# A change to a kernel

A Trainium2 kernel in Tile. Each change is traced through the code before it is run; then its result is given, and at the end why.

## The inputs

From the reference program:

~~~python
D_MODEL = 1024
BATCH = 1
SEQ = 256
DEPTH = 1
MOBA_HEADS = 8
MOBA_HEAD_DIM = 64
MOBA_WIDTH = MOBA_HEADS * MOBA_HEAD_DIM
MOBA_ROT_DIM = MOBA_HEAD_DIM // 4
MOBA_BLOCK = 256
MOBA_TOPK = 3
MOBA_Q_CHUNK = 128
MLA_HEADS = 8
MLA_NOPE = 64
MLA_ROPE = 32
MLA_V = 64
MLA_Q_LORA = 384
MLA_KV_LORA = 256
MLA_WIDTH = MLA_HEADS * MLA_V
MLA_Q_BLOCK = 128
ROPE_THETA = 500000.0
D_FF = 4 * D_MODEL
EPS = 1e-6
IN_WIDTH = 3 * MOBA_WIDTH + MLA_Q_LORA + MLA_KV_LORA + MLA_ROPE + 2 * D_MODEL
D_MIX = D_MODEL
D_A = D_MIX // 2
D_B = D_MIX - D_A
A_GROUPS = 8
A_GROUP_DIM = D_A // A_GROUPS
CHUNK = 128
B_HEADS = 8
HEAD_DIM = D_B // B_HEADS
DILATED_BRANCHES = ((128, 1), (512, 4), (2048, 16))
ROPE_THETA_2 = 10000.0
D_IN = 2 * D_A + 3 * D_B
N_KEYS = 128
N_EXPERTS = N_KEYS * N_KEYS
PEER_HEADS = 8
PEER_TOPK = 16
D_KEY = 256
PEER_TOKEN_BLOCK = 128
_drawn_inputs = setup_inputs
def setup_inputs(seed=0):
    out = dict(first_inputs(seed))
    for name, value in second_inputs(seed + 1).items():
        if name != "x":
            out[name + "_2"] = value
    return out
def setup_inputs(seed=0):
    import zlib
    import numpy as np
    out = dict(_drawn_inputs(seed))
    spreads = {}
    factors = {'b_gate': 8.0,
     'norm1_g_2': 3.334,
     'ln_v_g_2': 18.437,
     'ln_v_b_2': 17.411,
     'b_spatial_2': 18.636,
     'out_norm_a_g_2': 20.526,
     'out_norm_b_g_2': 18.256,
     'norm2_g_2': 14.881,
     'final_norm_g_2': 8.361}
    for name, (base, spread) in spreads.items():
        noise = np.random.default_rng([zlib.crc32(name.encode()), seed]).standard_normal(out[name].shape)
        drawn = base * np.exp(spread * noise) if base else spread * noise
        out[name] = __import__('jax').numpy.asarray(drawn.astype(out[name].dtype))
    for name, factor in factors.items():
        out[name] = (out[name] * factor).astype(out[name].dtype)
    return out
~~~

## The kernel

This version passes the check below. Parts that the changes do not touch are left out, as marked.

~~~python
from contextlib import ExitStack
import numpy as np
import concourse.bass as bass
import concourse.tile as tile
from concourse import mybir
from concourse._compat import with_exitstack
F32 = mybir.dt.float32
F32R = mybir.dt.float32r
I32 = mybir.dt.int32
U32 = mybir.dt.uint32
AF = mybir.ActivationFunctionType
OP = mybir.AluOpType
AX = mybir.AxisListType
PSUM = bass.MemoryType.PSUM
DRAM = bass.MemoryType.DRAM
P = 128
S = 256
TB = 2
D = 1024
KB = 8
EPS = 1e-6
NEG = -1.0e30
LOW = -3.0e38
NE = 16384
# ... lines 25 to 31 stand in the diff
C_R2 = C_DIL + 512
C_FREQ = C_R2 + 128
C_I50 = C_FREQ + 24
C_TOK = C_I50 + 50
C_N = C_TOK + 2
STAIR = [(0, 0, 1, 16), (16, 1, 1, 8), (24, 2, 1, 5), (29, 3, 1, 4), (33, 4, 1, 3), (36, 5, 3, 2), (42, 8, 8, 1)]
NCAND = 50
W1_BLOCKS = [(1536, 384), (1920, 288), (0, 512), (512, 512), (1024, 512)]
def constants():
    c = np.zeros((P, C_N), np.float32)
    q = np.arange(P)[:, None]
    k = np.arange(P)[None, :]
    c[:, C_CAUS + 128:C_CAUS + 256] = np.where(k <= q, 0.0, NEG)
    for tb in range(TB):
        i = tb * P + np.arange(P)[:, None]
# ... lines 47 to 50 left out
    for tb in range(TB):
# ... lines 52 to 59 left out
    c[:, C_TOK + 1] = P + np.arange(P)
    return c
@with_exitstack
def block_kernel(ctx: ExitStack, tc: tile.TileContext, a, out, dbg=None):
    nc = tc.nc
    vec, act, pe, pool = nc.vector, nc.scalar, nc.tensor, nc.gpsimd
    const = ctx.enter_context(tc.tile_pool(name="const", bufs=1))
    ring = ctx.enter_context(tc.tile_pool(name="ring", bufs=1))
    small = ctx.enter_context(tc.tile_pool(name="small", bufs=4))
    hp = ctx.enter_context(tc.tile_pool(name="hp", bufs=1))
    ps = ctx.enter_context(tc.tile_pool(name="ps", bufs=1, space=PSUM))
    dram = ctx.enter_context(tc.tile_pool(name="dram", bufs=1, space=DRAM))
    xres = dram.tile([P, TB, D], F32, name="xres")
    gd = dram.tile([NE * S, 1], F32, name="gd")
    def dump(name, t):
# ... lines 75 to 96 stand in the diff
        return got
# ... lines 98 to 104 stand in the diff
        if line[0]:
# ... lines 106 to 111 stand in the diff
        matmul(p, xl, yh, False, last)
    def split(p, h, l):
        act.activation(h, p, AF.Copy)
        vec.tensor_tensor(l, p, h.bitcast(F32), op=OP.subtract)
    def acc(shape):
        return ps.tile(shape, F32, name="acc", bufs=4)
    def mid(shape):
        return ps.tile(shape, F32, name="mid", bufs=2)
    def tps(shape):
        return ps.tile(shape, F32, name="tps", bufs=2)
    def rsqrt(s0, s1=0.0):
        x, x2, y, t, z = (small.tile([P, 1], F32, name=f"rs_{n}") for n in ("x", "x2", "y", "t", "z"))
        c = 0.375 * 0.375
        vec.tensor_scalar(x, s0, EPS, s1, op0=OP.add, op1=OP.add)
        vec.tensor_scalar(y.bitcast(I32), x.bitcast(I32), -0.5, float(0x5F3759DF), op0=OP.mult, op1=OP.add)
        vec.tensor_scalar(t, y, x, y, op0=OP.mult, op1=OP.mult)
        vec.tensor_scalar(t, t, -10.0 / 3.0, t, op0=OP.add, op1=OP.mult)
        vec.tensor_scalar(y, t, 5.0, y, op0=OP.add, op1=OP.mult)
        vec.tensor_scalar(x2, x, c, None, op0=OP.mult)
        vec.tensor_scalar(t, y, x2, y, op0=OP.mult, op1=OP.mult)
        vec.tensor_scalar(z, y, c, None, op0=OP.mult)
        vec.tensor_scalar(t, t, -10.0 / 3.0, t, op0=OP.add, op1=OP.mult)
        vec.tensor_scalar(z, t, 5.0, z, op0=OP.add, op1=OP.mult)
        return z
    def rstd(srcs, junk, n):
        s = small.tile([P, 2], F32, name="ssq")
        for i, src in enumerate(srcs):
            act.activation(junk[:, i * 512:i * 512 + src.shape[1]], src, AF.Square, scale=float(n) ** -0.5,
                           accum_out=s[:, i:i + 1])
        return rsqrt(s[:, 0:1], s[:, 1:2] if len(srcs) > 1 else 0.0)
    def parts(pl=hp):
        return (pl.tile([P, TB, KB, P], F32R, name="hh"), pl.tile([P, TB, KB, P], F32R, name="hl"))
    def gain_row(pl, name, n, tag="gain"):
        g = pl.tile([P, n], F32, name=tag, bufs=2 if tag == "gain" else 1)
        ap = a[name]
        act.dma_start(out=g[:, :n], in_=bass.AP(tensor=ap.tensor, offset=ap.offset, ap=[[0, P], [1, n]]))
        return g[:, :n]
    def transpose_split(src, nk, dsth, dstl):
        for k0 in range(0, nk, 4):
# ... lines 151 to 167 stand in the diff
            vec.scalar_tensor_tensor(y[:, c], pp[b], r, gain[:, c], op0=OP.mult, op1=OP.mult)
            vec.tensor_tensor(x[:, c], x[:, c], y[:, c], op=OP.add)
    def project(xh, xl, nk, blocks):
        for _ in projecting(xh, xl, nk, blocks):
            pass
    def projecting(xh, xl, nk, blocks, step=1):
        got = []
        for name, u0, units, w, emit in blocks:
            ws = []
            for n, pieces in enumerate(units):
                for (h, l), c in zip(weights(name, u0 + n, pieces), pieces):
                    ws += [(h[:, j:j + w], l[:, j:j + w]) for j in range(0, c, w)]
            got.append((ws, w, emit))
        for tb in range(TB):
            for ws, w, emit in got:
                p = acc([P, 512])
# ... lines 184 to 189 stand in the diff
    def rows_product(xh, xl, name, done):
        ws = [w for u in range(4) for w in weights(name, u)]
        for tb in range(TB):
            pp = [acc([P, 512]) for b in range(2)]
            for k in range(KB):
# ... lines 195 to 200 stand in the diff
            pass
    def stations(name, u, xh, xl, tile_, done):
        w = weights(name, u)
        p = tile_([P, 2, S])
        for n in range(2):
            for k in range(KB):
# ... lines 207 to 212 stand in the diff
    def rope(dst, src, cos, sin, nh, half, wk):
        c = cos.unsqueeze(1).to_broadcast([P, nh, half])
        s = sin.unsqueeze(1).to_broadcast([P, nh, half])
        x1, x2 = src[:, :, :half], src[:, :, half:]
        for d, y1, y2, op in ((dst[:, :, :half], x1, x2, OP.subtract), (dst[:, :, half:], x2, x1, OP.add)):
            t = wk.tile([P, 2, 8, 32], F32, name="rope_t", bufs=2)
            ta, tb_ = t[:, 0, :nh, :half], t[:, 1, :nh, :half]
            vec.tensor_tensor(ta, y1, c, op=OP.mult)
            vec.tensor_tensor(tb_, y2, s, op=OP.mult)
            vec.tensor_tensor(d, ta, tb_, op=op)
    def attention(wk, heads, masks, causal, filler):
        keys = [P if causal and tb == 0 else S for tb in range(TB)]
        cols = [slice(tb * keys[0], tb * keys[0] + keys[tb]) for tb in range(TB)]
        blocks = [(0, 0), (0, 1), (1, 1)] if causal else [(0, 0), (0, 1), (1, 0), (1, 1)]
        sm, po = {}, {}
        def scores_(i):
            q, k, v, scale, done = heads[i]
# ... lines 230 to 232 left out
            r = small.tile([P, TB], F32, name="at_r")
            for tb in range(TB):
                matmul(p[:, cols[tb]], q[:, tb, :], k[:, :keys[tb] // P, :], True, True)
            for tb in range(TB):
                vec.tensor_tensor_reduce(s[:, cols[tb]], p[:, cols[tb]], masks[tb], 1.0, LOW, op0=OP.add, op1=OP.max,
                                         accum_out=m[:, tb:tb + 1])
            vec.tensor_scalar(m, m, -scale, None, op0=OP.mult)
            for tb in range(TB):
                act.activation(s[:, cols[tb]], s[:, cols[tb]], AF.Exp, bias=m[:, tb:tb + 1], scale=scale,
                               accum_out=r[:, tb:tb + 1])
            vec.reciprocal(r, r)
            for tb in range(TB):
                vec.tensor_scalar(s[:, cols[tb]], s[:, cols[tb]], r[:, tb:tb + 1], None, op0=OP.mult)
        def turned(i):
            s = sm[i]
# ... lines 248 to 254 stand in the diff
            q, k, v, scale, done = heads[i]
            if i % 2 == 0:
                po[0] = acc([P, S])
            o, st = po[0][64 * (i % 2):64 * (i % 2) + 64], sm.pop(i)
            matmul(o, v(0), st[:, 0:2, :], True, False)
            if causal:
                matmul(o[:, P:], v(1), st[:, 2, :], False, True)
            else:
# ... lines 263 to 269 stand in the diff
            next(filler, None)
            turned(i)
            if i + 2 < len(heads):
# ... lines 273 to 288 stand in the diff
        c = float(np.sqrt(2.0 / np.pi))
        y = wk.tile([P, 512], F32, name="at_s", bufs=3)
        x = wk.tile([P, 4, P], F32, name="at_t", bufs=2).rearrange("p a b -> p (a b)")
        act.activation(y, p, AF.Square)
        act.activation(x, p, AF.Copy)
        vec.tensor_scalar(y, y, 0.044715, 1.0, op0=OP.mult, op1=OP.add)
        vec.tensor_tensor(y, y, x, op=OP.mult)
        act.activation(y, y, AF.Tanh, scale=c)
        vec.tensor_scalar(y, y, 0.5, 0.5, op0=OP.mult, op1=OP.add)
        vec.tensor_tensor(dst, y, x, op=OP.mult)
    p1 = ExitStack()
    xp = p1.enter_context(tc.tile_pool(name="xp", bufs=1))
    x = [xp.tile([P, D], F32, name=f"x{tb}") for tb in range(TB)]
    nc.sync.dma_start(out=x[0], in_=a["x"][0])
    g_pre = gain_row(xp, "g_pre_mix", D)
    ident = const.tile([P, P], F32, name="ident")
    act.dma_start(out=ident, in_=a["ident"])
    nc.sync.dma_start(out=x[1], in_=a["x"][1])
    b1 = ExitStack()
    wk = b1.enter_context(tc.tile_pool(name="wk1", bufs=1))
    b1b = ExitStack()
# ... lines 310 to 316 stand in the diff
    act.dma_start(out=tok, in_=a["consts"][:, C_I50:])
    post = const.tile([P, TB], I32, name="post")
    act.dma_start(out=post, in_=a["positions"])
    bgate = const.tile([P, 16], F32, name="bgate")
    act.dma_start(out=bgate, in_=a["b_gate"])
    gq = gain_row(wk, "g_q_norm", 384, tag="gq")
    gkv = gain_row(wk, "g_kv_norm", 256, tag="gkv")
    cqh = wkb.tile([P, TB, 4, P], F32R, name="oah")
    cql = wkb.tile([P, TB, 4, P], F32R, name="oal")
    ckh = wkb.tile([P, TB, 4, P], F32R, name="obh")
    ckl = wkb.tile([P, TB, 4, P], F32R, name="obl")
    krr = [wk.tile([P, 1, 32], F32, name=f"krr{tb}") for tb in range(TB)]
    qaT = wk.tile([P, TB, 4, P], F32, name="qaT")
    kaT = wk.tile([P, TB, 4, P], F32, name="kaT")
    va = wk.tile([P, TB, 512], F32, name="va")
    qbT = wk.tile([P, TB, 8, P], F32, name="qbT")
    kbT = wk.tile([P, TB, 8, P], F32, name="kbT")
    vb = wk.tile([P, TB, 512], F32, name="vb")
    def cnat(p):
        c = wk.tile([P, 512], F32, name="cnat", bufs=2)
        if p is not None:
            act.activation(c[:, :p.shape[1]], p, AF.Copy)
# ... lines 339 to 349 stand in the diff
            rope(c.rearrange("p (h d) -> p h d", h=8)[:, :, :16], p.rearrange("p (h d) -> p h d", h=8)[:, :, :16],
                 rcos[:, tb, 0:8], rsin[:, tb, 0:8], 8, 8, wk)
            heads_T(c, 4, P, dst[:, tb])
        return emit
    def emit_va(tb, p):
        act.activation(va[:, tb, :], p, AF.Copy)
    def emit_uq(b):
        def emit(tb, p):
            c = cnat(p)
            rope(c[:, :384].rearrange("p (h d) -> p h d", h=4)[:, :, 64:],
                 p.rearrange("p (h d) -> p h d", h=4)[:, :, 64:], rcos[:, tb, 8:24], rsin[:, tb, 8:24], 4, 16, wk)
            heads_T(c[:, :384], 4, 96, qbT[:, tb, 4 * b:4 * b + 4, :])
        return emit
    def emit_ukv(b):
        def emit(tb, p):
# ... lines 365 to 367 left out
            act.activation(cv[:, :, :64], pv[:, :, :64], AF.Copy)
# ... lines 369 to 372 left out
    whole = [(1024, 1024)] * 2
    project(hh, hl, KB, [(f"w_in_n{W1_BLOCKS[0][0]}", 0, [(768, 768)] * 2, 384, emit_cq)])
# ... lines 375 to 382 left out
    for tb in range(TB):
        vec.tensor_scalar(ang[:, tb, :], cst[:, C_FREQ:C_FREQ + 24], posf[:, tb:tb + 1], None, op0=OP.mult)
    vec.tensor_scalar(trn, ang, float(1.0 / (2.0 * np.pi)), 12582912.0, op0=OP.mult, op1=OP.add)
    vec.tensor_scalar(trn, trn, -12582912.0, None, op0=OP.add)
    rest = 2.0 * np.pi
    for bits in (8, 9, 9, 24):
# ... lines 389 to 391 left out
        vec.scalar_tensor_tensor(ang, trn, -c, ang, op0=OP.mult, op1=OP.add)
# ... lines 393 to 395 left out
    act.activation(rcos, ang, AF.Sin, scale=-1.0, bias=hpi)
    vec.tensor_scalar(bgate, bgate, 0.5, None, op0=OP.mult)
    project(hh, hl, KB, [(f"w_in_n{W1_BLOCKS[1][0]}", 0, [(576, 576)] * 2, 288, emit_ckv)])
    for b, emit in ((2, emit_rot(qaT)), (3, emit_rot(kaT)), (4, emit_va)):
        project(hh, hl, KB, [(f"w_in_n{W1_BLOCKS[b][0]}", 0, whole, 512, emit)])
    for b in range(2):
        project(ckh, ckl, 2, [("w_ukv", b, [(1024,)], 512, emit_ukv(b))])
        project(cqh, cql, 3, [("w_uq", b, [(768, 384)], 384, emit_uq(b))])
# ... lines 404 to 408 left out
    gates = wkb.tile([P, 16, S], F32, name="gates")
    def out_parts(oh, ol):
        def done(n, p):
            split(p.rearrange("p (b t) -> p b t", b=TB), oh[:, :, n, :], ol[:, :, n, :])
        return done
    def gate_done(u, p):
        for n in range(2):
            act.activation(gates[:, 2 * u + n, :], p[:, n, :], AF.Tanh, scale=0.5, bias=bgate[:, 2 * u + n:2 * u + n + 1])
    def gating():
        for u in range(8):
            yield from stations("w_gate", u, hh, hl, acc, gate_done)
    def whole_head(t):
        return lambda h: t[:96, :, h, :]
    attention(wk, [head(pair(qaT), pair(kaT), va, h, 0.125, out_parts(oah, oal)) for h in range(8)]
              + [head(whole_head(qbT), whole_head(kbT), vb, h, 96.0 ** -0.5, out_parts(obh, obl)) for h in range(8)],
# ... lines 424 to 430 stand in the diff
        for n in range(2):
            n8 = 2 * u + n
            pp = [mid([P, S]), mid([P, S])]
            for p, oh, ol, base in ((pp[0], oah, oal, 0), (pp[1], obh, obl, 4)):
                for k in range(4):
                    h, l = (w[:, (base + k) * P:(base + k + 1) * P] for w in ws[n])
                    mm3(p, h, l, oh[:, :, k, :], ol[:, :, k, :], k == 0, k == 3)
            ma = wkb.tile([P, S], F32, name="ma", bufs=2)
            mb = wkb.tile([P, S], F32, name="mb", bufs=2)
            vec.scalar_tensor_tensor(ma, gates[:, n8, :], 1.0, pp[0], op0=OP.add, op1=OP.mult)
            vec.scalar_tensor_tensor(mb, gates[:, 8 + n8, :], 1.0, pp[1], op0=OP.add, op1=OP.mult)
            vec.tensor_tensor(ma, ma, mb, op=OP.add)
            mv = ma.rearrange("p (b t) -> p b t", b=TB)
            act.activation(mh[:, :, n8, :], mv, AF.Copy, scale=0.5)
            vec.scalar_tensor_tensor(ml[:, :, n8, :], mv, 0.5, mh[:, :, n8, :].bitcast(F32), op0=OP.mult, op1=OP.subtract)
    b1b.close()
    b1b = ExitStack()
    wk = b1b.enter_context(tc.tile_pool(name="wkm", bufs=1, side="right", reuse_waits="tile"))
    hh, hl = parts(wk)
    gpm = gain_row(wk, "g_post_mix", D)
# ... lines 451 to 459 stand in the diff
    NZ = 32
    gz = gd.rearrange("(n p f) o -> n p (f o)", p=P, n=NZ)
    zero = wk.tile([P, NE * S // (P * NZ)], F32, name="zero")
    vec.memset(zero, 0.0)
    def zeros(n0, n1):
        for n in range(n0, n1):
            after(last_raw[0], nc.sync.dma_start(out=gz[n], in_=zero))
    mf = {}
    def up_done(u, p):
        r = wk.tile([P, 2, S], F32, name="mr", bufs=2)
        act.activation(r, p, AF.Relu)
        vec.tensor_tensor(r, r, r, op=OP.mult)
        mf[u] = (wk.tile([P, 2, S], F32R, name="mfh", bufs=5), wk.tile([P, 2, S], F32R, name="mfl", bufs=5))
        split(r, *mf[u])
    def down(us, pp, done=None):
        ws = {u: weights("w_down", u) for u in us}
        for tt in ([[0], [1]] if len(us) > 1 else [[0, 1]]):
            for u in us:
                for n in range(2):
                    for tb in tt:
                        t = slice(tb * P, (tb + 1) * P)
                        for b in range(2):
# ... lines 482 to 493 stand in the diff
            t = slice(tb * P, (tb + 1) * P)
# ... lines 495 to 505 stand in the diff
    LAST = 4
    for u in range(16):
        if u >= 3 and u + 1 < 16:
            station("w_up", u - 3, hh, hl, mid, lambda v, p: up_done(v + 4, p))
        zeros(2 * u, 2 * u + 2)
        if pp is None:
            pp = [[acc([P, 512]) for b in range(2)] for tb in range(TB)]
        if u < 16 - LAST:
# ... lines 514 to 520 stand in the diff
    wk = b2.enter_context(tc.tile_pool(name="wk2", bufs=1, side="right", reuse_waits="tile"))
    qT = wk.tile([P, TB, 4, P], F32, name="qT")
    kT = wk.tile([P, TB, 4, P], F32, name="kT")
    vd = wk.tile([P, TB, 512], F32, name="vd")
    ua = wk.tile([P, TB, 512], F32, name="ua")
    vn = wk.tile([P, TB, 512], F32, name="vn")
    wsp = wk.tile([P, 8, P], F32, name="wsp")
    act.dma_start(out=wsp, in_=a["w_spatial"])
    bsp = const.tile([P, 8], F32, name="bsp")
    act.dma_start(out=bsp, in_=a["b_spatial"])
    skey = const.tile([P, 2, P], F32, name="skey")
    act.dma_start(out=skey, in_=a["sub_keys"])
    lng = gain_row(wk, "ln_v_g", 512, tag="lng")
    lnb = gain_row(wk, "ln_v_b", 512, tag="lnb")
    ong = gain_row(wk, "out_norm_g", 512, tag="ong")
    ong_t = wk.tile([P, 4], F32, name="ong_t")
    act.dma_start(out=ong_t, in_=a["out_norm_gt"])
    ones2 = wk.tile([P, 2], F32, name="ones2")
    vec.memset(ones2, 1.0)
    gn2 = gain_row(xp, "norm2_g", D)
    def emit_rot2(dst):
        def emit(tb, p):
# ... lines 543 to 546 left out
            heads_T(c, 4, P, dst[:, tb])
        return emit
    def emit_vd(tb, p):
        act.activation(vd[:, tb, :], p, AF.Copy)
    def emit_ua(tb, p):
        gelu(ua[:, tb, :], p, wk)
    def emit_v(tb, p):
# ... lines 554 to 559 left out
        r = rsqrt(mv[:, 1:2])
        vec.tensor_scalar(c, c, mv[:, 0:1], r, op0=OP.subtract, op1=OP.mult)
        vec.tensor_tensor(c, c, lng, op=OP.mult)
        vec.tensor_tensor(vn[:, tb, :], c, lnb, op=OP.add)
    mxh, mxl = parts(wk)
    xnh, xnl = parts()
    project(hh, hl, KB, [("w_in_2", 4, whole, 512, emit_rot2(qT)), ("w_in_2", 6, whole, 512, emit_rot2(kT))])
    project(hh, hl, KB, [("w_in_2", 8, whole, 512, emit_vd)])
    ssq = wk.tile([P, 2, TB], F32, name="mix_ssq")
    sq = wk.tile([P, 4, S], F32, name="mix_sq")
    def dilated(n, p):
        act.activation(sq[:, n, :], p, AF.Square)
        pv = p.rearrange("p (b t) -> p b t", b=TB)
        h, l = mxh[:, :, 4 + n, :], mxl[:, :, 4 + n, :]
        act.activation(h, pv, AF.Copy, scale=ong_t[:, n:n + 1])
        vec.scalar_tensor_tensor(l, pv, ong_t[:, n:n + 1], h.bitcast(F32), op0=OP.mult, op1=OP.subtract)
    def gated():
        for u, emit in ((2, emit_v), (0, emit_ua)):
# ... lines 578 to 622 stand in the diff
    HG = 2
    turns = [None]
    def turn_of(i):
        if turns[0] is not None:
            after(turns[0], i)
    def best16(vals, idx, src, n, first=False):
        w = pq.tile([P, P], F32, name="tk_w", bufs=2)
        i = vec.max(vals[:, 0:8], src)
        if first:
            turn_of(i)
        vec.max_index(idx[:, 0:8], vals[:, 0:8], src)
# ... lines 634 to 644 stand in the diff
    def rank(h, tb):
        if (h // HG, tb) not in halves:
            halves[h // HG, tb] = (pq.tile([P, HG, 2, 16], F32, name=f"hv{h // HG}{tb}"),
                                   pq.tile([P, HG, 2, 16], U32, name=f"hi{h // HG}{tb}"))
        hv, hi = halves[h // HG, tb]
        s = ranked.pop((h, tb))
# ... lines 651 to 673 stand in the diff
        turn_of(vec.tensor_scalar(hf[:, :, 0, :], hi[:, :, 0, :], 128.0, None, op0=OP.mult))
        turn_of(vec.tensor_copy(hf[:, :, 1, :], hi[:, :, 1, :]))
        cand = pq.tile([P, HG, NCAND], F32, name="cand")
        ecand = pq.tile([P, HG, NCAND], F32, name="ecand")
        for dst, src in ((cand, hv), (ecand, hf)):
            for o, i0, r, c in STAIR:
                turn_of(vec.tensor_tensor(dst[:, :, o:o + r * c].rearrange("p h (r c) -> p h r c", c=c),
                                          src[:, :, 0, i0:i0 + r].unsqueeze(3).to_broadcast([P, HG, r, c]),
                                          src[:, :, 1, 0:c].unsqueeze(2).to_broadcast([P, HG, r, c]), op=OP.add))
            yield
        sc = pq.tile([P, HG, 16], F32, name="sc16")
        pos = pq.tile([P, HG, 16], U32, name="pos")
        posf = pq.tile([P, HG, 16], F32, name="posf")
        ef = pq.tile([P, HG, 16], F32, name="ef")
        i50 = tok[:, :NCAND]
        for h in range(HG):
            best16(sc[:, h, :], pos[:, h, :], cand[:, h, :], NCAND)
            yield
        vec.tensor_copy(posf, pos)
        for h in range(HG):
            for k in range(16):
                junk = pq.tile([P, NCAND], F32, name="ejunk", bufs=3)
                vec.scalar_tensor_tensor(junk, i50, posf[:, h, k:k + 1], ecand[:, h, :], op0=OP.is_equal,
                                         op1=OP.mult, accum_out=ef[:, h, k:k + 1])
                if k % 8 == 7:
                    yield
        lin = pq.tile([P, HG, 16], U32, name="lin", bufs=8)
        turns[0] = vec.tensor_scalar(lin, ef, float(S), tok[:, NCAND + tb:NCAND + tb + 1], op0=OP.mult, op1=OP.add)
        gw = pq.tile([P, HG, 16], F32, name="gw", bufs=8)
        vec.tensor_tensor(gw, sc, sc[:, :, 0:1].to_broadcast([P, HG, 16]), op=OP.subtract)
        act.activation(gw, gw, AF.Exp)
        gs = pq.tile([P, HG], F32, name="gs")
        vec.tensor_reduce(gs, gw, axis=AX.X, op=OP.add)
        vec.reciprocal(gs, gs)
        vec.tensor_tensor(gw, gw, gs.unsqueeze(2).to_broadcast([P, HG, 16]), op=OP.mult)
        halves[g, tb] = (lin, gw)
        yield
    waiting = [[]]
    def scatter(h, tb):
        if waiting:
            waiting[0].append((h, tb))
            return
        lin, gw = halves[h // HG, tb]
        for k in range(16):
            d = pool.indirect_dma_start(
                out=gd, out_offset=bass.IndirectOffsetOnAxis(ap=lin[:, h % HG, k:k + 1], axis=0),
                in_=gw[:, h % HG, k:k + 1], in_offset=None, compute_op=OP.add)
            for other, o in scattered:
                if other == (h, tb) or other[1] != tb:
                    tc.declare_no_dep(d.ins, o.ins, reason="other rows of the table")
            after(pool_split[0], d)
            scattered.append(((h, tb), d))
# ... lines 726 to 734 stand in the diff
                if tb:
                    scatter(g * HG + 1, 0)
                    scatter(g * HG + 1, 1)
                for h, t in list(ranked)[:2]:
                    rank(h, t)
# ... lines 740 to 759 stand in the diff
        act.activation(acts[u], p, AF.Gelu_apprx_tanh)
    def u_unit(u):
        station("expert_u", u, xnh, xnl, mid, u_done)
    NU = NCHUNK // 2
    for u in range(NACT):
        u_unit(u)
        for _ in range(2):
            next(later, None)
    for _ in later:
        pass
    pqs.close()
    pv = ctx.enter_context(tc.tile_pool(name="pv", bufs=1, reuse_waits="tile"))
    gtab = {}
    po = [[acc([P, 512]) for b in range(2)] for tb in range(TB)]
    def v_units(us, done=None):
        ws, wt = {}, {}
        for u in us:
# ... lines 777 to 780 left out
            w = acts.pop(u)
            d = vec.tensor_tensor(w, w, gtab[u // 2][:, 2 * (u % 2):2 * (u % 2) + 2, :], op=OP.mult)
            after(last_split[0], d)
            wt[u] = (pv.tile([P, 2, S], F32R, name="ah", bufs=2), pv.tile([P, 2, S], F32R, name="al", bufs=2))
            split(w, *wt[u])
            ws[u] = weights("expert_v", u)
        for tt in ([[0], [1]] if len(us) > 1 else [[0, 1]]):
            for u in us:
                for n in range(2):
                    for tb in tt:
                        t = slice(tb * P, (tb + 1) * P)
                        for b in range(2):
                            c = slice(b * 512, (b + 1) * 512)
                            mm3(po[tb][b], wt[u][0][:, n, t], wt[u][1][:, n, t], ws[u][n][0][:, c], ws[u][n][1][:, c],
                                u + n == 0, u == NU - 1 and n == 1)
            if done:
                done(tt[0])
    fin = []
    def finish(tb):
        if not fin:
            y = hp.tile([P, TB, D], F32, name="hh")
            z = hp.tile([P, TB, D], F32, name="hl")
            pool.dma_start(out=y, in_=xres)
            ap = a["final_norm_g"]
            pool.dma_start(out=z[:, 1, :], in_=bass.AP(tensor=ap.tensor, offset=ap.offset, ap=[[0, P], [1, D]]))
            fin.extend([y, z])
        y, z, gfin = fin[0][:, tb, :], fin[1][:, 0, :], fin[1][:, 1, :]
        for b in range(2):
            c = slice(b * 512, (b + 1) * 512)
            vec.tensor_tensor(y[:, c], y[:, c], po[tb][b], op=OP.add)
        r = rstd([y[:, :512], y[:, 512:]], z, D)
        for b in range(2):
            c = slice(b * 512, (b + 1) * 512)
# ... lines 814 to 820 left out
def _cols(w, blocks, group):
# ... lines 822 to 824 left out
    for n0, n in blocks:
        for g in range(0, k, group):
            us.append(r[g:g + group, :, n0:n0 + n].transpose(1, 0, 2).reshape(P, group * n))
# ... lines 828 to 834 left out
def layout(i):
    i = {k: np.asarray(v) for k, v in i.items()}
    a = {"consts": constants(), "ident": np.eye(P, dtype=np.float32)}
    a["x"] = i["x"].reshape(TB, P, D)
# ... lines 839 to 861 left out
    a["w_out_2"] = _rows(i["w_out_2"][0])
    a["w_query_n"] = _cols(i["w_query_2"][0], [(0, 512), (512, 512)], 4)
    a["w_query"] = _station(i["w_query_2"][0][:, 1024:])
    u = i["expert_u_2"][0].reshape(NCHUNK // 2, 2, P, KB, P)
# ... lines 866 to 868 left out
def kernel(**inputs):
# ... lines 870 to 876 left out
    out = nc.dram_tensor("out_0_dram", (S, D), F32, kind="ExternalOutput").ap()
# ... lines 878 to 880 left out
    return r.results[0]["out_0_dram"].reshape(1, S, D)
~~~

## The check

Each version is built for the chip and then run in the instruction-level simulator with its race detector on. The run must end, and the outputs must be finite and agree with the reference within bounds. A version can fail by a data race, a semaphore race, a deadlock, NaN or inf, wrong values, a read of memory that it has not written, or a refusal by the build. The simulator fills memory that was never written with NaN and refuses most reads of bytes that still belong to an earlier tile. Tile gives a tile its slot at its first write; tiles of one tag take their slots in the order in which the code first writes them, while other ready work may be reordered; a deadlock over slots is found when the kernel is built.

## Change 1, to the kernel above

~~~diff
--- before.py
+++ after.py
@@ -25,7 +25,7 @@
 NCHUNK = NE // P
 NACT = 52
 NSC = 8
-QSTEPS = (11, 13, 6)
+QSTEPS = (13, 6)
 UCOLS = 2048
 C_CAUS = 0
 C_DIL = C_CAUS + 256
@@ -75,22 +75,21 @@
         if dbg and name in dbg:
             for tb in range(TB):
                 act.dma_start(out=dbg[name][:, tb, :], in_=t[tb])
-    extra, last_raw, last_split = [], [None], [None]
-    turn = [0, 0]
+    cycle, last_raw, last_split = [ring], [None], [None]
+    count = [0, 0]
     helpers = [[vec, vec, pool]]
     def weights(name, u, pieces=(1024, 1024)):
         raw = ring.tile([P, UCOLS], F32, name="raw", bufs=3)
         last_raw[0] = nc.sync.dma_start(out=raw[:, :sum(pieces)], in_=a[name][u])
-        turn[0] += 1
-        pl = (extra + [ring])[turn[0] % (1 + len(extra))]
+        count[0] += 1
+        pl = cycle[count[0] % len(cycle)]
         got, c0 = [], 0
         for n in pieces:
-            b = 2 if extra[1:] and pl is extra[1] else 4
-            h = pl.tile([P, 1024], F32R, name="wh", bufs=b)
-            l = pl.tile([P, 1024], F32R, name="wl", bufs=b)
+            h = pl.tile([P, 1024], F32R, name="wh", bufs=2 * cycle.count(pl) if len(cycle) > 1 else 4)
+            l = pl.tile([P, 1024], F32R, name="wl", bufs=2 * cycle.count(pl) if len(cycle) > 1 else 4)
             act.activation(h[:, :n], raw[:, c0:c0 + n], AF.Copy)
-            turn[1] += 1
-            eng = helpers[0][turn[1] % len(helpers[0])]
+            count[1] += 1
+            eng = helpers[0][count[1] % len(helpers[0])]
             last_split[0] = eng.tensor_tensor(l[:, :n], raw[:, c0:c0 + n], h[:, :n].bitcast(F32), op=OP.subtract)
             got.append((h, l))
             c0 += n
@@ -98,7 +97,8 @@
     def after(first, second):
         tc.add_manual_dep(second.ins, first.ins.name, mybir.DependencyInfo(
             mybir.DependencyClass.NoSync, mybir.DependencyReason.DATA), reason="issue order")
-    line = [False, None]
+    line = [True, None]
+    late = []
     def matmul(p, x, y, start, stop):
         in_line(pe.matmul(p, x, y, start=start, stop=stop))
     def in_line(i):
@@ -106,6 +106,20 @@
             if line[1] is not None:
                 after(line[1], i)
             line[1] = i
+    def turn(out, src):
+        in_line(pe.transpose(out, src, ident))
+    def defer(n, f):
+        late.append([n, f])
+    def tick(n=1):
+        for e in late:
+            e[0] -= n
+        due = [e for e in late if e[0] <= 0]
+        late[:] = [e for e in late if e[0] > 0]
+        for e in reversed(due):
+            e[1]()
+    def settle():
+        while late:
+            tick(100)
     def mm3(p, xh, xl, yh, yl, first, last):
         matmul(p, xh, yh, first, False)
         matmul(p, xh, yl, False, False)
@@ -151,17 +165,17 @@
             n = min(4, nk - k0)
             p = tps([P, 4, P])
             for k in range(n):
-                pe.transpose(p[:, k, :], src[:, (k0 + k) * P:(k0 + k + 1) * P], ident)
+                turn(p[:, k, :], src[:, (k0 + k) * P:(k0 + k + 1) * P])
             split(p[:, :n, :], dsth[:, k0:k0 + n, :], dstl[:, k0:k0 + n, :])
-    def norm_parts(wk, src, n, gain, dsth, dstl):
-        y = wk.tile([P, D], F32, name="ny", bufs=2)
+    def norm_parts(wk, src, n, gain, dsth, dstl, wait):
+        y = xp.tile([P, D], F32, name="ny", bufs=2)
         r = rstd([src[:, c:min(c + 512, n)] for c in range(0, n, 512)], y, n)
         for c in range(0, n, 512):
             e = min(c + 512, n)
             vec.scalar_tensor_tensor(y[:, c:e], src[:, c:e], r, gain[:, c:e], op0=OP.mult, op1=OP.mult)
-            transpose_split(y[:, c:e], (e - c) // P, dsth[:, c // P:e // P, :], dstl[:, c // P:e // P, :])
+        defer(wait, lambda: transpose_split(y[:, :n], n // P, dsth, dstl))
     def residual(wk, x, pp, gain):
-        y = wk.tile([P, D], F32, name="ny", bufs=2)
+        y = xp.tile([P, D], F32, name="ny", bufs=2)
         r = rstd(pp, y, D)
         for b in range(2):
             c = slice(b * 512, (b + 1) * 512)
@@ -184,6 +198,7 @@
                 for k in range(nk):
                     mm3(p[:, :w], xh[:, tb, k, :], xl[:, tb, k, :], *ws[k], k == 0, k == nk - 1)
                     if k == nk - 1:
+                        tick()
                         emit(tb, p[:, :w])
                     if k % step == step - 1:
                         yield
@@ -195,6 +210,7 @@
                 for b in range(2):
                     c = slice(b * 512, (b + 1) * 512)
                     mm3(pp[b], xh[:, tb, k, :], xl[:, tb, k, :], ws[k][0][:, c], ws[k][1][:, c], k == 0, k == KB - 1)
+            tick()
             done(tb, pp)
     def station(*args):
         for _ in stations(*args):
@@ -207,6 +223,7 @@
                 h, l = (y[:, k * P:(k + 1) * P] for y in w[n])
                 mm3(p[:, n, :], h, l, xh[:, :, k, :], xl[:, :, k, :], k == 0, k == KB - 1)
                 if n == 1 and k == KB - 1:
+                    tick()
                     done(u, p)
                 if k % 4 == 3:
                     yield
@@ -248,7 +265,7 @@
             t = tps([P, 4, P])
             for n, (kt, tb) in enumerate(blocks):
                 c = cols[tb].start + kt * P
-                in_line(pe.transpose(t[:, n, :], s[:, c:c + P], ident))
+                turn(t[:, n, :], s[:, c:c + P])
             sm[i] = wk.tile([P, 4, P], F32, name="at_t", bufs=2)
             act.activation(sm[i][:, :len(blocks), :], t[:, :len(blocks), :], AF.Copy)
         def values(i):
@@ -263,7 +280,7 @@
                 matmul(o, v(1), st[:, 2:4, :], False, True)
             if i % 2:
                 done(po[0])
-        line[:] = [True, None]
+        settle()
         scores_(0)
         scores_(1)
         for i in range(len(heads)):
@@ -273,16 +290,17 @@
                 scores_(i + 2)
             next(filler, None)
             values(i)
-        line[0] = False
         for _ in filler:
             pass
     def head(qT, kT, v, h, scale, done):
         return (qT(h), kT(h), lambda kt: v[:, kt, h * 64:(h + 1) * 64], scale, lambda p: done(h // 2, p))
     def heads_T(src, nblk, width, dst):
-        p = tps([P, 4, P])
-        for b in range(nblk):
-            pe.transpose(p[:width, b, :], src[:, b * width:(b + 1) * width], ident)
-        act.activation(dst[:width], p[:width, :nblk, :], AF.Copy)
+        def f():
+            p = tps([P, 4, P])
+            for b in range(nblk):
+                turn(p[:width, b, :], src[:, b * width:(b + 1) * width])
+            act.activation(dst[:width], p[:width, :nblk, :], AF.Copy)
+        defer(1, f)
     def pair(t):
         return lambda h: t[64 * (h % 2):64 * (h % 2) + 64, :, h // 2, :]
     def gelu(dst, p, wk):
@@ -310,7 +328,8 @@
     wkb = b1b.enter_context(tc.tile_pool(name="wk1b", bufs=1, side="right"))
     hh, hl = parts()
     for tb in range(TB):
-        norm_parts(wk, x[tb], D, g_pre, hh[:, tb], hl[:, tb])
+        norm_parts(wk, x[tb], D, g_pre, hh[:, tb], hl[:, tb], 1 + tb)
+    tick()
     cst = xp.tile([P, C_I50], F32, name="cst")
     act.dma_start(out=cst, in_=a["consts"][:, :C_I50])
     tok = const.tile([P, C_N - C_I50], F32, name="tok")
@@ -339,11 +358,11 @@
         return c
     def emit_cq(tb, p):
         c = cnat(p)
-        norm_parts(wk, c[:, :384], 384, gq, cqh[:, tb], cql[:, tb])
+        norm_parts(wk, c[:, :384], 384, gq, cqh[:, tb], cql[:, tb], 2)
     def emit_ckv(tb, p):
         c = cnat(p)
         rope(krr[tb], c[:, 256:288].rearrange("p (h d) -> p h d", h=1), rcos[:, tb, 8:24], rsin[:, tb, 8:24], 1, 16, wk)
-        norm_parts(wk, c[:, :256], 256, gkv, ckh[:, tb], ckl[:, tb])
+        norm_parts(wk, c[:, :256], 256, gkv, ckh[:, tb], ckl[:, tb], 2)
     def emit_rot(dst):
         def emit(tb, p):
             c = cnat(p)
@@ -424,7 +443,8 @@
               caus, True, gating())
     b1.close()
     b1 = ExitStack()
-    extra.append(b1.enter_context(tc.tile_pool(name="wkx", bufs=1, reuse_waits="tile")))
+    wkx = b1.enter_context(tc.tile_pool(name="wkx", bufs=1, reuse_waits="tile"))
+    cycle[:] = [ring, wkx] * 2
     mh, ml = parts()
     for u in range(4):
         ws = weights("w_branch", u)
@@ -451,9 +471,9 @@
     gpr = gain_row(wk, "g_pre_mlp", D)
     def mixed(tb, pp):
         residual(wk, x[tb], pp, gpm)
-        norm_parts(wk, x[tb], D, gpr, hh[:, tb], hl[:, tb])
+        norm_parts(wk, x[tb], D, gpr, hh[:, tb], hl[:, tb], 1 + tb)
     rows_product(mh, ml, "w_out", mixed)
-    extra.append(wk)
+    cycle[:] = [ring, wkx, ring, wkx, wk]
     dump("x1", x)
     gpo = gain_row(xp, "g_post_mlp", D)
     g_n1 = gain_row(xp, "norm1_g", D)
@@ -482,12 +502,13 @@
                             c = slice(b * 512, (b + 1) * 512)
                             mm3(pp[tb][b], mf[u][0][:, n, t], mf[u][1][:, n, t], ws[u][n][0][:, c], ws[u][n][1][:, c],
                                 u + n == 0, u == 15 and n == 1)
+            tick()
             if done:
                 done(tt[0], pp[tt[0]])
     hn, hnl = parts()
     def mlp_done(tb, pp):
         residual(wk, x[tb], pp, gpo)
-        norm_parts(wk, x[tb], D, g_n1, hn[:, tb], hnl[:, tb])
+        norm_parts(wk, x[tb], D, g_n1, hn[:, tb], hnl[:, tb], 1 + tb)
     def up_first(b):
         mf[2 * b], mf[2 * b + 1] = ([wk.tile([P, 2, S], F32R, name=n, bufs=5) for n in ("mfh", "mfl")] for _ in range(2))
         def emit(tb, p):
@@ -495,11 +516,13 @@
             r = wk.tile([P, 2, S], F32, name="mr", bufs=2).rearrange("p a b -> p (a b)")
             act.activation(r, p, AF.Relu)
             vec.tensor_tensor(r, r, r, op=OP.mult)
-            q = tps([P, 4, P])
-            for k in range(4):
-                pe.transpose(q[:, k, :], r[:, k * P:(k + 1) * P], ident)
-            for n in range(2):
-                split(q[:, 2 * n:2 * n + 2, :], mf[2 * b + n][0][:, :, t], mf[2 * b + n][1][:, :, t])
+            def f():
+                q = tps([P, 4, P])
+                for k in range(4):
+                    turn(q[:, k, :], r[:, k * P:(k + 1) * P])
+                for n in range(2):
+                    split(q[:, 2 * n:2 * n + 2, :], mf[2 * b + n][0][:, :, t], mf[2 * b + n][1][:, :, t])
+            defer(1, f)
         return emit
     project(hh, hl, KB, [("w_up_n", 2 * b, whole, 512, up_first(b)) for b in range(2)])
     pp = None
@@ -514,7 +537,7 @@
             down([u], pp)
     down(range(16 - LAST, 16), pp, mlp_done)
     dump("x2", x)
-    extra.pop()
+    cycle[:] = [ring, wkx] * 2
     b1b.close()
     hh, hl = hn, hnl
     b2 = ExitStack()
@@ -578,45 +601,43 @@
             yield from projecting(hh, hl, KB, [("w_in_2", u, whole, 512, emit)], 2)
     attention(wk, [head(pair(qT), pair(kT), vd, h, 0.125, dilated) for h in range(8)],
               [cst[:, C_DIL + tb * S:C_DIL + (tb + 1) * S] for tb in range(TB)], False, gated())
+    ws = [w for u in range(4) for w in weights("w_out_2", u)]
+    ys = []
     for tb in range(TB):
         p = acc([P, 8, 64])
         for gi in range(8):
-            pe.matmul(p[:, gi, :], wsp[:, gi, :], vn[:, tb, gi * 64:(gi + 1) * 64], start=True, stop=True)
+            matmul(p[:, gi, :], wsp[:, gi, :], vn[:, tb, gi * 64:(gi + 1) * 64], True, True)
         o = wk.tile([P, 512], F32, name="onat", bufs=2)
         vec.tensor_tensor(o.rearrange("p (g c) -> p g c", g=8), p, bsp.unsqueeze(2).to_broadcast([P, 8, 64]), op=OP.add)
         vec.tensor_tensor(o, o, ua[:, tb, :], op=OP.mult)
-        y = wk.tile([P, D], F32, name="ny", bufs=2)[:, :512]
-        act.activation(y, o, AF.Square, scale=512.0 ** -0.5, accum_out=ssq[:, 0, tb:tb + 1])
-        y = wk.tile([P, D], F32, name="ny", bufs=2)[:, :512]
-        vec.tensor_tensor(y, o, ong, op=OP.mult)
-        transpose_split(y, 4, mxh[:, tb, 0:4, :], mxl[:, tb, 0:4, :])
-    def mixer_tail():
-        p = tps([P, TB, 2])
-        for tb in range(TB):
-            for n in range(4):
-                pe.matmul(p[:, tb, :], sq[:, n, tb * P:(tb + 1) * P], ones2, start=n == 0, stop=n == 3)
-        vec.tensor_scalar(ssq[:, 1, :], p[:, :, 0], 1.0 / 512.0, None, op0=OP.mult)
-        ra = [rsqrt(ssq[:, 0, tb:tb + 1]) for tb in range(TB)]
-        rb = [rsqrt(ssq[:, 1, tb:tb + 1]) for tb in range(TB)]
-        ws = [w for u in range(4) for w in weights("w_out_2", u)]
-        for tb in range(TB):
-            for b in range(2):
-                c = slice(b * 512, (b + 1) * 512)
-                for first, r in ((4, rb), (0, ra)):
-                    p = acc([P, 512])
-                    for k in range(first, first + 4):
-                        mm3(p, mxh[:, tb, k, :], mxl[:, tb, k, :], ws[k][0][:, c], ws[k][1][:, c], k == first,
-                            k == first + 3)
-                    vec.scalar_tensor_tensor(x[tb][:, c], p, r[tb], x[tb][:, c], op0=OP.mult, op1=OP.add)
-            act.dma_start(out=xres[:, tb, :], in_=x[tb])
-            norm_parts(wk, x[tb], D, gn2, xnh[:, tb], xnl[:, tb])
-    mixer_tail()
+        y = xp.tile([P, D], F32, name="ny", bufs=2)
+        act.activation(y[:, 512:], o, AF.Square, scale=512.0 ** -0.5, accum_out=ssq[:, 0, tb:tb + 1])
+        vec.tensor_tensor(y[:, :512], o, ong, op=OP.mult)
+        ys.append(y)
+    p = tps([P, TB, 2])
+    for tb in range(TB):
+        for n in range(4):
+            matmul(p[:, tb, :], sq[:, n, tb * P:(tb + 1) * P], ones2, n == 0, n == 3)
+    vec.tensor_scalar(ssq[:, 1, :], p[:, :, 0], 1.0 / 512.0, None, op0=OP.mult)
+    rb = [rsqrt(ssq[:, 1, tb:tb + 1]) for tb in range(TB)]
+    ra = [rsqrt(ssq[:, 0, tb:tb + 1]) for tb in range(TB)]
+    def mixed_half(tb, first, r):
+        for b in range(2):
+            c = slice(b * 512, (b + 1) * 512)
+            p = acc([P, 512])
+            for k in range(first, first + 4):
+                mm3(p, mxh[:, tb, k, :], mxl[:, tb, k, :], ws[k][0][:, c], ws[k][1][:, c], k == first, k == first + 3)
+            vec.scalar_tensor_tensor(x[tb][:, c], p, r[tb], x[tb][:, c], op0=OP.mult, op1=OP.add)
+    for tb in range(TB):
+        mixed_half(tb, 4, rb)
+        transpose_split(ys[tb][:, :512], 4, mxh[:, tb, 0:4, :], mxl[:, tb, 0:4, :])
+    for tb in range(TB):
+        mixed_half(tb, 0, ra)
+        tick()
+        act.dma_start(out=xres[:, tb, :], in_=x[tb])
+        norm_parts(wk, x[tb], D, gn2, xnh[:, tb], xnl[:, tb], 1 + tb)
     dump("x3", x)
-    extra.clear()
     b2.close()
-    b1.close()
-    p1.close()
-    pk = ctx.enter_context(tc.tile_pool(name="pk", bufs=1, reuse_waits="tile"))
     pqs = ExitStack()
     pq = pqs.enter_context(tc.tile_pool(name="pq", bufs=1, side="right", reuse_waits="tile"))
     scattered = []
@@ -634,11 +655,11 @@
         vec.match_replace(w[:, :n], vals[:, 0:8], src, LOW)
         vec.max(vals[:, 8:16], w[:, :n])
         return vec.max_index(idx[:, 8:16], vals[:, 8:16], w[:, :n])
-    halves, ranked = {}, {}
+    halves, ranked, done = {}, {}, set()
     def scores(h, tb, q):
         p = tps([P, 2, P])
         for n in range(2):
-            pe.matmul(p[:, n, :], q[:, n, :], skey[:, n, :], start=True, stop=True)
+            matmul(p[:, n, :], q[:, n, :], skey[:, n, :], True, True)
         s = pq.tile([P, 2, P], F32, name="sc", bufs=NSC)
         act.activation(s, p, AF.Copy)
         ranked[h, tb] = s
@@ -651,23 +672,24 @@
         for n in range(2):
             i = best16(hv[:, h % HG, n, :], hi[:, h % HG, n, :], s[:, n, :], P, True)
         turns[0] = i
+        done.add((h, tb))
     def query_first(b):
         def emit(tb, p):
             y = pq.tile([P, 512], F32, name="qn", bufs=1)
             act.activation(y, p, AF.Copy)
-            t = tps([P, 4, P])
-            for k in range(4):
-                pe.transpose(t[:, k, :], y[:, k * P:(k + 1) * P], ident)
-            q = pq.tile([P, 4, P], F32, name="q", bufs=2)
-            act.activation(q, t, AF.Copy)
-            for n in range(2):
-                scores(2 * b + n, tb, q[:, 2 * n:2 * n + 2, :])
+            def f():
+                t = tps([P, 4, P])
+                for k in range(4):
+                    turn(t[:, k, :], y[:, k * P:(k + 1) * P])
+                q = pq.tile([P, 4, P], F32, name="q", bufs=2)
+                act.activation(q, t, AF.Copy)
+                defer(1, lambda: [scores(2 * b + n, tb, q[:, 2 * n:2 * n + 2, :]) for n in range(2)])
+            defer(1, f)
         return emit
     def query_done(u, p):
         q = pq.tile([P, 2, S], F32, name="q", bufs=2)
         act.activation(q, p, AF.Copy)
-        for tb in range(TB):
-            scores(u + 4, tb, q[:, :, tb * P:(tb + 1) * P])
+        defer(1, lambda: [scores(u + 4, tb, q[:, :, tb * P:(tb + 1) * P]) for tb in range(TB)])
     def pairs(g, tb):
         hv, hi = halves[g, tb]
         hf = pq.tile([P, HG, 2, 16], F32, name="hf")
@@ -726,9 +748,11 @@
     def routing():
         for g in range(4):
             for tb in range(TB):
-                for h in range(HG):
-                    if (g * HG + h, tb) in ranked:
-                        rank(g * HG + h, tb)
+                for h in range(g * HG, (g + 1) * HG):
+                    while h < 8 and (h, tb) not in ranked and (h, tb) not in done:
+                        yield
+                    if (h, tb) in ranked:
+                        rank(h, tb)
                         yield
                 yield from pairs(g, tb)
                 scatter(g * HG, tb)
@@ -740,20 +764,22 @@
                     yield
     helpers[0] = [pool]
     later = routing()
-    project(xnh, xnl, KB, [("w_query_n", 0, whole, 512, query_first(0))])
+    project(xnh, xnl, KB, [("w_query_n", 2 * b, whole, 512, query_first(b)) for b in range(2)])
     for _ in range(QSTEPS[0]):
-        next(later)
-    project(xnh, xnl, KB, [("w_query_n", 2, whole, 512, query_first(1))])
-    for _ in range(QSTEPS[1]):
         next(later)
     for u in range(4):
         station("w_query", u, xnh, xnl, mid, query_done)
-        for _ in range(QSTEPS[2]):
+        for _ in range(QSTEPS[1]):
             next(later)
     pool_split = last_split[:]
     for h, tb in waiting.pop():
         scatter(h, tb)
     helpers[0] = [vec]
+    settle()
+    cycle[:] = [ring]
+    b1.close()
+    p1.close()
+    pk = ctx.enter_context(tc.tile_pool(name="pk", bufs=1, reuse_waits="tile"))
     acts = {}
     def u_done(u, p):
         acts[u] = pk.tile([P, 2, S], F32, name="acts", bufs=NACT)
~~~

### Trace

1. The diff, hunk by hunk.
- `QSTEPS` becomes (13, 6).
- `weights`: a pool list `cycle` replaces `extra`, and the `wh`/`wl` `bufs` come from `cycle.count(pl)`.
- `line = [True, None]`: every PE instruction sent through `matmul` or `turn` is chained from the start.
- New `turn`, `defer`, `tick`, `settle`.
- `norm_parts`, `heads_T`, `up_first`, `query_first`, `query_done` postpone PE work. `ny` moves to `xp`.
- `tick()` is added in `projecting`, `rows_product`, `stations`, `down`.
- `attention` calls `settle()`.
- `cycle` is reassigned where `extra` was appended to and popped; `extra.clear()` goes, and `cycle[:] = [ring]` stands later, before `b1.close()`.
- The mixer tail is rewritten around `mixed_half`.
- `scores` goes through `matmul`; `done` and a waiting loop enter `routing`.
- Both query projections become one call. `b1`, `p1` close and `pk` opens later.

2. Slots of `wh`/`wl`. `cycle=[ring]` gives 4. `[ring, wkx] * 2` gives 2*2 = 4 each. `[ring, wkx, ring, wkx, wk]` gives 4, 4 and 2. Each pool's tag thus keeps one `bufs` value throughout. Largest holdings: `w_out`, `w_out_2`, the paired `w_in_2`, `w_up_n` and `w_query_n` calls, and the last `down`, each 4 units of 2 tiles. Alternating over two pools places 2 units (4 tiles) in each. Any 4 consecutive places of the five-cycle use ring at most twice, wkx twice and wk once (2 tiles). All fit. The merged query call fits only while `wkx` is open, and `b1.close()` now stands after it.

3. First norms: is `hh[:, 1]` written before it is read? Defers are 1 and 2; the explicit `tick()` runs tb 0 and leaves tb 1 at 1. `project` of block 0 ends tb 0 at k = 7, calls `tick()`, and tb 1 is transposed before its matmuls. Then `emit_cq` defers 2 each: the two `ckv` ticks run cq0 and cq1, and the `qaT` ticks run ckv0 and ckv1. `ckh` is read in `w_ukv`, later. Closed.

4. `ny`, two slots. Order: x0, x1, cq0, cq1, ckv0, ckv1. cq0 needs x0's transposes (run by the explicit tick). cq1 needs x1's (run at the first project's tb 0). ckv0 is written right after the tick that runs cq0, and ckv1 after cq1. In `mixed`, the residual and norm of tb 0 take both slots; the tick before `done(1, pp)` runs the first norm's transposes, so both are free again. `mlp_done` repeats this. No first write precedes in code the last read of its slot's former tile.

5. One-tick defers on `cnat`. `heads_T` reads `c` at the next tick, which stands before the next `emit`, so two slots suffice. Its closure binds `src, nblk, width, dst` by call. The middle of `emit_ukv` and `emit_rot2` is left out; their visible `heads_T` call fits. The last `uq` transposes are pending at `attention`, where `settle()` precedes `scores_(0)`, with `wk1` still open.

6. Later two-tick norms. `mixed(1)` leaves wait 2. `up_first` has two blocks, so tb 0 gives two ticks and `hh[:, 1]` exists before tb 1. The same holds for `hn[:, 1]` with the `w_in_2` blocks 4 and 6, and for `xnh[:, 1]` with the merged query call; a one-block call would have been one tick short. Across `b1b.close()` and `b2.close()` the pending closures touch only `y` in `xp`, `ident` in `const`, `hn`/`xnh` in `hp`, and `tps`, none of which close there.

7. `up_first`. The last pending `f` is (b=1, tb=1), which fills `mf[2]`, `mf[3]`. `down([0])` reads `mf[0]`, complete because f(b=0, tb=1) ran at the last project tick. The tick in `down([0])` runs the pending one, before `down([2])`. `mr` has two slots with one outstanding. `mfh` first writes go 0, 1, 2, 3, then 4 at u = 3: five slots. At u = 4, `mf[5]` takes the slot that `down([0])` freed.

8. Mixer tail. `ys` holds both `ny` slots; can `norm_parts` then get one? Both `transpose_split(ys[tb]...)` calls precede it in code, so yes. The square goes to `y[:, 512:]` and the product to `y[:, :512]`, disjoint. `rs_z` has four slots holding rb0, rb1, ra0, ra1; the fifth, in `norm_parts` of tb 0, takes rb0's, last read in `mixed_half(0, 4, rb)`. The `mxh` 4..7 chunks come from `dilated`, 0..3 from the transposes, both before their readers. `x` takes the two halves' sums in sequence, the same values as before. In the `tps` tile each tb group ends before the other starts, so clearing the bank's has_written bits costs nothing (the Trainium skill's PSUM page says a first matmul clears the bits, not the data).

9. Query chain. Let emits be 0..3 in order (b0,tb0), (b1,tb0), (b0,tb1), (b1,tb1). f(t) runs at tick t+1, its scores S(t) at t+2. `tick` goes in reverse, so f(t) runs before S(t-1). `q` has two slots: f(t) takes q(t-2)'s, whose S(t-2) ran a tick earlier. `qn` with one slot: f(t-1) runs before emit t. At station 0 the tick runs f(3), then S(2); `query_done(0)` takes q2's slot, now read. At station 1 Q(0) and S(3) both run before `query_done(1)`. Closed.

10. `routing` and `sc` (8 slots). After the project, heads 0..3 of tb 0 are ranked. Thirteen steps: 2 ranks, 9 yields of `pairs`, then (2,0) and (3,0). Station 0 brings (0,1), (1,1): 6 steps are 2 ranks and 4 of `pairs`. Station 1 brings four more scores (10 made, 6 ranked); its steps end `pairs` and rank (4,0). Station 2: 12 made, ranks (4,1), starts pairs(1,0), because (2,0) and (3,0) are in `done`. Station 3: 14 made, 10 ranked by its end. `settle()` makes 16, so 6 are live. Never above 8. The `while` cannot spin in the draining loop, since all sixteen scores exist by then. `next(later)` takes 37 of at least 88 yields, so no StopIteration.

11. The PE chain: can it wait on itself? Each `acc`, `mid`, `tps` tile is evacuated by instructions that code order places before the next write of its slot, deferred bodies included, and chain edges follow code order. Program order is therefore a legal execution of both, so no cycle is seen. PSUM users are left to Tile's own dependencies.

12. Space and stacks. `ny` (8 KiB) leaves the work pools for `xp`, so the sum is unchanged there. While `pq` lives with `wkx` (32 KiB) and `xp` (about 28 KiB), `pk` with 52 * 2 KiB is not yet open. `b1` closes before `p1` on the left; `pq` is on the right.

13. Names. `turn` no longer denotes a list, and the printed uses are all `count`. The `done` set is shadowed only by parameters and locals. `mixed_half` reads `ws`, set before it and not rebound until after. Lines 404 to 408 are not shown.

14. Weighing: nothing found fails. The riskiest new access is the read of `xnh[:, 1]` in the merged query project, closed by two `tick()` calls in tb 0 against `1 + tb` = 2. The forecast is a pass, with residual doubt over build-time slot ordering under the longer PE chain.

Verdict before the run: it passes the check (chance of passing: 85 in 100).

### Result

The version passed the check.

## Why change 1 passed

A near version deadlocked:

~~~text
DeadlockException: Deadlock detected!
Tile gain_4098 (needed by I-4099, InstDMACopy from kernel.py::162) is waiting for a slot of tag 'gain' (without tag= or offset=, a tile's tag is its name) of pool 'xp' (bufs=2); all of that tag's slots are held by gain_2381, gain_2383.
Tile wh_2429 (needed by I-2431, InstActivation from kernel.py::91) is waiting for a slot of tag 'wh' (without tag= or offset=, a tile's tag is its name) of pool 'wkm' (bufs=2); all of that tag's slots are held by wh_2399, wh_2403.
[cut]
~~~

From that version to this one (the hunks that bear on the fault; 6 others are left out):

~~~diff
--- before.py
+++ after.py
@@ -76,5 +76,5 @@
             for tb in range(TB):
                 act.dma_start(out=dbg[name][:, tb, :], in_=t[tb])
-    extra, last_raw, last_split = [], [None], [None]
+    cycle, last_raw, last_split = [ring], [None], [None]
     count = [0, 0]
     helpers = [[vec, vec, pool]]
@@ -83,10 +83,9 @@
         last_raw[0] = nc.sync.dma_start(out=raw[:, :sum(pieces)], in_=a[name][u])
         count[0] += 1
-        pl = (extra + [ring])[count[0] % (1 + len(extra))]
+        pl = cycle[count[0] % len(cycle)]
         got, c0 = [], 0
         for n in pieces:
-            b = 2 if extra[1:] and pl is extra[1] else 4
-            h = pl.tile([P, 1024], F32R, name="wh", bufs=b)
-            l = pl.tile([P, 1024], F32R, name="wl", bufs=b)
+            h = pl.tile([P, 1024], F32R, name="wh", bufs=2 * cycle.count(pl) if len(cycle) > 1 else 4)
+            l = pl.tile([P, 1024], F32R, name="wl", bufs=2 * cycle.count(pl) if len(cycle) > 1 else 4)
             act.activation(h[:, :n], raw[:, c0:c0 + n], AF.Copy)
             count[1] += 1
@@ -445,5 +444,6 @@
     b1.close()
     b1 = ExitStack()
-    extra.append(b1.enter_context(tc.tile_pool(name="wkx", bufs=1, reuse_waits="tile")))
+    wkx = b1.enter_context(tc.tile_pool(name="wkx", bufs=1, reuse_waits="tile"))
+    cycle[:] = [ring, wkx] * 2
     mh, ml = parts()
     for u in range(4):
@@ -474,5 +474,5 @@
         norm_parts(wk, x[tb], D, gpr, hh[:, tb], hl[:, tb], 1 + tb)
     rows_product(mh, ml, "w_out", mixed)
-    extra.append(wk)
+    cycle[:] = [ring, wkx, ring, wkx, wk]
     dump("x1", x)
     gpo = gain_row(xp, "g_post_mlp", D)
~~~

The place most likely to break is the paired `w_up_n` project. It loads four units, eight `wh` tiles, before any matmul, and `for tb in range(TB):` needs all four for tb 0 before tb 1 releases the first.

The near version rotates over `(extra + [ring])`, three pools, so units 1 and 4 fall in one pool. By the printed calls, units 31 and 34 both give index 1, `wk`, whose b is 2. The message agrees: `wh_2429` waits in `wkm`, held by `wh_2399` and `wh_2403`. Likely these are unit 4 and unit 1. Unit 1 is released only after tb 1 of block 0, which `after(line[1], i)` puts behind tb 0 of block 1, which needs unit 4. The `gain_4098` wait is likely downstream, its two holders being `gpo` and `g_n1`.

In the passing kernel the same three-pool rotation stood, but `line = [False, None]` left tb 1 of block 0 free to issue early.

Here `cycle[:] = [ring, wkx, ring, wkx, wk]` gives any four consecutive units at most one `wk` place (2 slots) and two each of `ring` and `wkx` (4 slots). The rule, that one tag's held tiles must fit its slots under the imposed PE order, comes from the code and the message.

On a chip. No chip run of this version is shown, and a pass in the simulator leaves that open.

The trace in hindsight. Step 2 decided it: "Any 4 consecutive places of the five-cycle use ring at most twice, wkx twice and wk once" recounts correctly, and it is exactly what the near version lacks. No step but a detail of step 5 is found false. The recounted yields (37 of at least 88), `q` slots and ticks hold. Step 11 argued the chain from PSUM tiles only and did not join it to the weight slots, though step 2's count supplies that. Step 14 named `xnh[:, 1]` as riskiest; the near version shows the `wk` slots were. Step 5 rested partly on left-out lines, as it said, but it is false where it speaks of a visible `heads_T` call in `emit_ukv`: lines 369 to 372 are left out, and of the two functions it names only `emit_rot2` has its `heads_T(c, 4, P, dst[:, tb])` printed. Step 13 noted lines not shown. The pass settles the build-time doubt about slot order under the longer chain.

To carry over. When a change chains all PE instructions in code order, recount for every call that holds several weight units at once how many land in each pool of the rotation, and compare with that pool's slots, because reordering that used to free a slot is gone.
